# A change to a kernel

A Trainium2 kernel in Tile. Each change is traced through the code before it is run; then its result is given, and at the end why.

## The inputs

From the reference program:

~~~python
D_MODEL = 1024
BATCH = 1
SEQ = 1024
DEPTH = 2
PLE_DIM = 256
SB_HEADS = 8
SB_HEAD_DIM = 64
SB_WIDTH = SB_HEADS * SB_HEAD_DIM
RW_HEADS = 8
RW_HEAD_DIM = 64
RW_WIDTH = RW_HEADS * RW_HEAD_DIM
RW_DECAY_LORA = 64
RW_AAA_LORA = 64
RW_GATE_LORA = 160
RW_GN_EPS = 64e-5
RW_IN = 3 * RW_WIDTH + RW_DECAY_LORA + RW_AAA_LORA + RW_GATE_LORA
HYB_IN = 3 * SB_WIDTH + RW_IN
HYB_OUT = SB_WIDTH + RW_WIDTH
MLA_HEADS = 16
MLA_NOPE = 64
MLA_ROPE = 32
MLA_V = 64
MLA_Q_RANK = 384
MLA_KV_RANK = 256
MLA_DOWN = MLA_Q_RANK + MLA_KV_RANK + MLA_ROPE
ROPE_THETA = 10000.0
FFN_DIM = 2816
CONV_WIDTH = 3
Q_BLOCK = 128
NORM_EPS = 1e-6
N_EVEN = (DEPTH + 1) // 2
N_ODD = DEPTH // 2
kernel_name = "hybrid_sb_rwkv7_mla_convglu"
F32 = jnp.float32
~~~

The reference program's inputs, by name, type and shape:

~~~text
x: float32 [1, 1024, 1024]
p: float32 [2, 1, 1024, 256]
positions: int32 [1, 1024]
attn_norm: float32 [2, 1024]
ffn_norm: float32 [2, 1024]
ffn_w_in: float32 [2, 1024, 5632]
ffn_conv_w: float32 [2, 3, 2816]
ffn_conv_b: float32 [2, 2816]
ffn_w_out: float32 [2, 2816, 1024]
ple_w_proj: float32 [2, 256, 1024]
ple_norm: float32 [2, 1024]
ple_gate_norm: float32 [2, 1024]
ple_w_gate: float32 [2, 1024, 1024]
hyb_w_in: float32 [1, 1024, 3360]
hyb_w_out: float32 [1, 1024, 1024]
rw_mu: float32 [1, 1824]
rw_w0: float32 [1, 512]
rw_w2: float32 [1, 64, 512]
rw_a0: float32 [1, 512]
rw_a2: float32 [1, 64, 512]
rw_g2: float32 [1, 160, 512]
rw_k_k: float32 [1, 512]
rw_k_a: float32 [1, 512]
rw_r_k: float32 [1, 8, 64]
rw_ln_w: float32 [1, 512]
rw_ln_b: float32 [1, 512]
mla_w_down: float32 [1, 1024, 672]
mla_q_norm: float32 [1, 384]
mla_kv_norm: float32 [1, 256]
mla_w_uq: float32 [1, 384, 1536]
mla_w_ukv: float32 [1, 256, 2048]
mla_w_o: float32 [1, 1024, 1024]
final_norm: float32 [1024]
~~~

## The kernel

This version passes the check below. Parts that the changes do not touch are left out, as marked.

~~~python
from contextlib import ExitStack
import numpy as np
import concourse.bacc as bacc
import concourse.bass as bass
import concourse.tile as tile
from concourse import mybir
from concourse.bass_utils import run_bass_kernel_spmd
from concourse.masks import make_identity
F32 = mybir.dt.float32
R = mybir.dt.float32r
I32 = mybir.dt.int32
BF = mybir.dt.bfloat16
AF = mybir.ActivationFunctionType
OP = mybir.AluOpType
AX = mybir.AxisListType
PSUM = bass.MemoryType.PSUM
P = 128
S = 1024
D = 1024
KD = D // P
BW = 512
NBLK = S // BW
FFN = 2816
NFT = FFN // P
NORM_EPS = 1e-6
GN_EPS = 64e-5
HEADS = 8
PAIRS = HEADS // 2
CH = 64
NCH = S // CH
LEAD = 0.8
AHEAD = 2
WAIT = 3
SB_COST = PAIRS * KD * (KD + 1) // 2
DECAY_C = float(np.exp(-0.5))
MLA_H = 16
QR = 384
KVR = 256
ROPE_HALF = 16
MLA_SCALE = 1.0 / float(np.sqrt(96.0))
COLS = {}
def _col_layout():
    at = 0
    for name, n in (
        ("attn_norm0", 8), ("attn_norm1", 8), ("ffn_norm0", 8), ("ffn_norm1", 8),
        ("ple_norm0", 8), ("ple_norm1", 8), ("ple_gate_norm0", 8), ("ple_gate_norm1", 8),
        ("final_norm", 8),
        ("conv_b0", NFT), ("conv_b1", NFT),
        ("conv_w00", NFT), ("conv_w01", NFT), ("conv_w02", NFT),
        ("conv_w10", NFT), ("conv_w11", NFT), ("conv_w12", NFT),
        ("mu_r", 4), ("mu_k", 4), ("mu_v", 4), ("mu_l", 1), ("mu_g", 2),
        ("w0", 4), ("a0", 4), ("k_k", 4), ("k_a", 4), ("r_k", 4), ("ln_w", 8), ("ln_b", 4),
        ("q_norm", 3), ("kv_norm", 2), ("inv_freq", 1), ("rope_sign", 1),
    ):
        COLS[name] = (at, n)
        at += n
    return at
NCOLS = _col_layout()
class Trunk:
    def __init__(self, ctx, tc, t):
        self.ctx, self.tc, self.nc, self.t = ctx, tc, tc.nc, t
    def constants(self):
        nc, tc = self.nc, self.tc
        cp = self.ctx.enter_context(tc.tile_pool(name="const", bufs=1))
        self.cols = cp.tile([P, NCOLS], F32, name="cols")
        nc.sync.dma_start(out=self.cols, in_=self.t["cols"])
        self.ident = cp.tile([P, P], F32, name="ident")
        make_identity(nc, self.ident)
        self.ones = cp.tile([P, P], F32, name="ones")
        nc.vector.memset(self.ones, 1.0)
        self.eps = cp.tile([P, 2], F32, name="eps")
        nc.vector.memset(self.eps[:, 0:1], NORM_EPS)
        nc.vector.memset(self.eps[:, 1:2], GN_EPS)
        self.identb = cp.tile([P, P], BF, name="identb")
        nc.vector.tensor_copy(out=self.identb, in_=self.ident)
        self.causal, self.before = [cp.tile([P, P], BF, name=n) for n in ("causal", "before")]
        for m, sign, cmp in ((self.causal, 1, OP.is_ge), (self.before, -1, OP.is_gt)):
            nc.vector.memset(m, 0.0)
            nc.gpsimd.affine_select(out=m, in_=m, pattern=[[sign, P]], base=0, channel_multiplier=-sign, compare_op=cmp, fill=-1e30)
    def col(self, name, i=0):
        at, n = COLS[name]
        return self.cols[:, at + i:at + i + 1]
    def sumsq_step(self, pool, acc, src, first):
        nc = self.nc
        if first:
            nc.scalar.activation(out=acc, in_=src, func=AF.Square)
        else:
            sq = pool.tile([P, BW], F32, name="sq", bufs=2)
            nc.scalar.activation(out=sq, in_=src, func=AF.Square)
            nc.vector.tensor_tensor(out=acc, in0=acc, in1=sq, op=OP.add)
    def rms_from(self, pool, psum, acc, n, out):
        nc = self.nc
        ps = psum.tile([P, BW], F32, name="mm")
        nc.tensor.matmul(ps, lhsT=self.ones, rhs=acc, start=True, stop=True)
        sd = pool.tile([P, BW], F32, name="sd", bufs=1)
        nc.scalar.activation(out=sd, in_=ps, func=AF.Sqrt, scale=1.0 / n, bias=self.eps[:, 0:1])
        nc.vector.reciprocal(out=out, in_=sd)
    def split(self, hi, lo, src, eng=None):
        nc = self.nc
        nc.scalar.copy(out=hi, in_=src)
        (eng or nc.gpsimd).tensor_tensor(out=lo, in0=src, in1=hi, op=OP.subtract)
    def split_scaled(self, hi, lo, src, g):
        nc = self.nc
        nc.scalar.activation(out=hi, in_=src, func=AF.Copy, scale=g)
        nc.vector.scalar_tensor_tensor(out=lo, in0=src, scalar=g, in1=hi, op0=OP.mult, op1=OP.subtract)
    def weights(self, wp, src, kt, m, tag="", rawbufs=None, bufs=None):
        nc = self.nc
        raw = wp.tile([P, kt, m], F32, name="wraw" + tag, bufs=rawbufs or self.wbufs[0])
        nc.sync.dma_start(out=raw, in_=src)
        bufs = bufs or self.wbufs[1]
        hi = wp.tile([P, kt, m], R, name="whi" + tag, bufs=bufs)
        lo = wp.tile([P, kt, m], R, name="wlo" + tag, bufs=bufs)
        self.split(hi, lo, raw)
        return hi, lo
    def mm3(self, ps, terms, first=True, last=True):
        nc = self.nc
        seq = []
        for (wh, wl), (xh, xl) in terms:
            seq += [(wh, xh), (wh, xl), (wl, xh)]
        for i, (w, x) in enumerate(seq):
            nc.tensor.matmul(ps, lhsT=w, rhs=x, start=first and i == 0, stop=last and i == len(seq) - 1)
    def linears(self, wp, pm, xs, jobs, major=False, before=None):
        ws = []
        for src, kt, m, evac in jobs:
            kp = min(kt, 4)
            ws.append([(k, kp, self.weights(wp, src[:, k:k + kp], kp, m)) for k in range(0, kt, kp)])
        blocks = [[b] for b in range(NBLK)] if major or len(jobs) > 1 else [range(NBLK)]
        for bl in blocks:
            got = []
            for (src, kt, m, evac), pieces in zip(jobs, ws):
                ps = {b: pm.tile([P, BW], F32, name="mm") for b in bl}
                for i, (k0, kp, (wh, wl)) in enumerate(pieces):
                    for b in bl:
                        xh, xl = xs[b]
                        self.mm3(ps[b][:m], [((wh[:, k], wl[:, k]), (xh[:, k0 + k], xl[:, k0 + k])) for k in range(kp)],
                                 first=i == 0, last=i == len(pieces) - 1)
                got.append((evac, ps))
            for b in bl:
                if before:
                    before(b)
                for evac, ps in got:
                    evac(b, ps[b])
    def operand(self, pool):
        return [(pool.tile([P, KD, BW], R, name="xh", bufs=NBLK), pool.tile([P, KD, BW], R, name="xl", bufs=NBLK))
                for b in range(NBLK)]
    def norm_split(self, pool, psum, h, xs, gname, row):
        accs, rb = [], []
        for b, (xh, xl) in enumerate(xs):
# ... lines 149 to 151 left out
            acc = row.tile([P, BW], F32, name="row")
# ... lines 153 to 155 left out
        def rms(b):
            rb.append(row.tile([P, BW], F32, name="row"))
            self.rms_from(pool, psum, accs[b], D, rb[b])
        return rb, rms
    def open_tail(self, ctx):
        tc = self.tc
        self.wbufs = 3, 6
        self.xp = ctx.enter_context(tc.tile_pool(name="x", bufs=NBLK))
        self.wp = ctx.enter_context(tc.tile_pool(name="w", bufs=2))
        self.sp = ctx.enter_context(tc.tile_pool(name="s", bufs=2))
        self.row = ctx.enter_context(tc.tile_pool(name="row", bufs=6))
        self.pm = ctx.enter_context(tc.tile_pool(name="mm", bufs=8, space=PSUM))
    def block_tile(self, i, dtype=F32):
        return self.mp.tile([P, BW], dtype, name="mh" if i % 2 == 0 else "ml", bufs=8)
# ... lines 170 to 176 left out
        def job(f):
            def ev(b, ps):
                bs = slice(b * BW, (b + 1) * BW)
                nc.vector.tensor_tensor(out=h[:, f, bs], in0=h[:, f, bs], in1=ps, op=OP.add)
            return t[name][f], KD, P, ev
        self.in_groups(xs, [job(f) for f in range(KD)])
    def in_groups(self, xs, jobs, head=3, tail=3, before=None):
        n = len(jobs)
        cuts = [0, head] + list(range(head + 1, n - tail + 1)) + [n]
        for a, b in zip(cuts, cuts[1:]):
            if a < b:
                self.linears(self.wp, self.pm, xs, jobs[a:b], before=None if a else before)
    def conv_glu(self, h, layer):
# ... lines 190 to 195 left out
        def gate_up(i):
            gt = sp.tile([P, 2 + S], F32, name="gt")
# ... lines 198 to 200 left out
            def gate(b, ps):
                nc.vector.tensor_tensor(out=gt[:, 2 + b * BW:2 + (b + 1) * BW], in0=ps, in1=rb[b], op=OP.mult)
            def up(b, ps):
                o = b * BW
                u = sp.tile([P, BW], F32, name="u")
                nc.vector.tensor_tensor(out=u, in0=ps, in1=rb[b], op=OP.mult)
                c0 = sp.tile([P, BW], F32, name="c0")
# ... lines 208 to 217 left out
        for c in range(NFT // group):
# ... lines 219 to 232 left out
            for b in range(NBLK):
                bs = slice(b * BW, (b + 1) * BW)
                for f in range(KD):
                    ps = pm.tile([P, BW], F32, name="mm")
# ... lines 237 to 239 left out
    def ple(self, h, layer):
        nc, t = self.nc, self.t
        wp, sp, pm = self.wp, self.sp, self.pm
        ph = [sp.tile([P, S], R, name="ph", tag="gt") for k in range(2)]
        pl = [[sp.tile([P, BW], R, name="pl", tag=("u", "c0")[k]) for b in range(NBLK)] for k in range(2)]
        for b in range(NBLK):
            bs = slice(b * BW, (b + 1) * BW)
            for k in range(2):
                praw = wp.tile([P, BW], F32, name="praw", tag="wraw", bufs=self.wbufs[0])
# ... lines 249 to 251 left out
        eacc = [self.row.tile([P, BW], F32, name="row") for b in range(NBLK)]
        for f in range(KD):
            wh, wl = self.weights(wp, t["ple_w_proj"][layer, f], 2, P)
            for b in range(NBLK):
                bs = slice(b * BW, (b + 1) * BW)
                ps = pm.tile([P, BW], F32, name="mm")
# ... lines 258 to 263 left out
        def before(b):
            rms(b)
            eb.append(self.row.tile([P, BW], F32, name="row"))
            self.rms_from(sp, pm, eacc[b], D, eb[b])
        def job(f):
            def ev(b, ps):
                bs = slice(b * BW, (b + 1) * BW)
                g = sp.tile([P, BW], F32, name="g", tag="u")
                nc.vector.tensor_tensor(out=g, in0=ps, in1=rb[b], op=OP.mult)
                nc.scalar.activation(out=g, in_=g, func=AF.Sigmoid)
                nc.vector.scalar_tensor_tensor(out=e[f][b], in0=e[f][b], scalar=self.col(f"ple_norm{layer}", f),
                                               in1=eb[b], op0=OP.mult, op1=OP.mult)
                nc.vector.tensor_tensor(out=g, in0=g, in1=e[f][b], op=OP.mult)
                nc.vector.tensor_tensor(out=h[:, f, bs], in0=h[:, f, bs], in1=g, op=OP.add)
            return t["ple_w_gate"][layer, f], KD, P, ev
        self.in_groups(xs, [job(f) for f in range(KD)], before=before)
    def final(self, h, out):
        nc, sp = self.nc, self.sp
        for b in range(NBLK):
            bs = slice(b * BW, (b + 1) * BW)
            acc = self.row.tile([P, BW], F32, name="row")
            r = self.row.tile([P, BW], F32, name="row")
# ... lines 286 to 293 left out
    def rope_tables(self, sp, cosb, sinb, ssgn):
# ... lines 295 to 304 left out
        half_pi = sp.tile([P, 1], F32, name="half_pi", bufs=1)
        nc.vector.memset(half_pi, float(np.pi / 2))
        for b in range(NBLK):
            bs = slice(b * BW, (b + 1) * BW)
            pos = sp.tile([P, BW], I32, name="pos", tag="u")
            nc.sync.dma_start(out=pos, in_=t["positions"][0:1, bs].to_broadcast((P, BW)))
            ang = sp.tile([P, BW], F32, name="ang", tag="u")
            nc.vector.tensor_copy(out=ang, in_=pos)
            nc.vector.tensor_scalar(out=ang, in0=ang, scalar1=self.col("inv_freq"), scalar2=None, op0=OP.mult)
            k = sp.tile([P, BW], F32, name="turns", tag="c0")
# ... lines 315 to 324 left out
    def mla_front(self, ctx, h, close_h):
        nc, tc, t = self.nc, self.tc, self.t
        wp, sp, pm, row = self.wp, self.sp, self.pm, self.row
        cosb, sinb = [sp.tile([P, S], F32, name=n, tag="gt") for n in ("cosb", "sinb")]
# ... lines 329 to 333 left out
        cp = ctx.enter_context(tc.tile_pool(name="mla_c", bufs=1, side="right"))
        qn = [cp.tile([P, 3, S], R, name=f"qn{i}") for i in range(2)]
        kvn = [cp.tile([P, 2, S], R, name=f"kvn{i}") for i in range(2)]
        krope = cp.tile([P, S], R, name="krope")
        def down(c, accs, f, src):
            def ev(b, ps):
                nc.vector.tensor_tensor(out=c[f][b], in0=ps, in1=rb[b], op=OP.mult)
                self.sumsq_step(sp, accs[b], c[f][b], f == 0)
            return t["mla_w_down"][src], KD, P, ev
        lat = []
        for nt in (3, 2):
            lat.append(([[self.block_tile(b) for b in range(NBLK)] for f in range(nt)],
                        [row.tile([P, BW], F32, name="row") for b in range(NBLK)]))
        def rotated(b, ps):
            bs = slice(b * BW, (b + 1) * BW)
            kr = self.block_tile(b)
            nc.vector.tensor_tensor(out=kr[64:], in0=ps[64:], in1=rb[b][64:], op=OP.mult)
            t1 = sp.tile([P, BW], F32, name="t1", tag="u")
            t2 = sp.tile([P, BW], F32, name="t2", tag="c0")
            nc.vector.tensor_tensor(out=t1[64:96], in0=kr[64:96], in1=cosb[64:96, bs], op=OP.mult)
            nc.vector.tensor_tensor(out=t2[64:96], in0=kr[96:128], in1=ssgn[b][96:128], op=OP.mult)
            nc.vector.tensor_tensor(out=t1[64:96], in0=t1[64:96], in1=t2[64:96], op=OP.add)
            self.split(krope[64:96, bs], krope[96:128, bs], t1[64:96], eng=nc.vector)
# ... lines 357 to 359 left out
        for (c, accs), dst, gname in zip(lat, (qn, kvn), ("q_norm", "kv_norm")):
            nt = len(c)
            for b in range(NBLK):
                bs = slice(b * BW, (b + 1) * BW)
                r = row.tile([P, BW], F32, name="row")
# ... lines 365 to 370 left out
    def mla_rope(self, qn, cosb, sinb):
# ... lines 372 to 374 left out
        for g in range(2):
            ws = [self.weights(wp, t["mla_w_uq"][8 + 2 * g + j], 3, P) for j in range(2)]
            for b in range(NBLK):
                bs = slice(b * BW, (b + 1) * BW)
                pr = []
                for wh, wl in ws:
                    ps = pm.tile([P, BW], F32, name="mm")
                    self.mm3(ps, [((wh[:, k], wl[:, k]), (qn[0][:, k, bs], qn[1][:, k, bs])) for k in range(3)])
                    pr.append(ps)
                a = [sp.tile([P, BW], F32, name=f"ra{j}", tag=("u", "c0")[j % 2]) for j in range(4)]
# ... lines 385 to 397 left out
    def mla_attention(self, qn, kvn, krope, qrope):
        nc, tc, t = self.nc, self.tc, self.t
        with ExitStack() as ctx:
            cp = ctx.enter_context(tc.tile_pool(name="at_c", bufs=1))
            wp = ctx.enter_context(tc.tile_pool(name="at_w", bufs=2))
            sp = ctx.enter_context(tc.tile_pool(name="at_s", bufs=2))
            qp = ctx.enter_context(tc.tile_pool(name="at_q", bufs=4))
            vp = ctx.enter_context(tc.tile_pool(name="at_v", bufs=2))
            pm = ctx.enter_context(tc.tile_pool(name="at_p", bufs=3, space=PSUM))
            ps_ = ctx.enter_context(tc.tile_pool(name="at_ps", bufs=3, space=PSUM))
            po = ctx.enter_context(tc.tile_pool(name="at_po", bufs=2, space=PSUM))
            mask = cp.tile([P, BW], F32, name="mask")
# ... lines 410 to 412 left out
            kh = [cp.tile([P, S], R, name=f"kh{i}") for i in range(4)]
            kl = [cp.tile([P, S], R, name=f"kl{i}") for i in range(4)]
# ... lines 415 to 419 left out
            def prep(p):
                if p % 2 == 0:
                    v = vp.tile([P, KD, 4 * 64], F32, name="v")
                    wh, wl = self.weights(wp, t["mla_w_uv"][p // 2], 2, 256, tag="v", rawbufs=1, bufs=1)
                    for tt in range(KD):
                        ts = slice(tt * P, (tt + 1) * P)
                        ps = pm.tile([P, BW], F32, name="mm")
# ... lines 427 to 429 left out
                qh = [qp.tile([P, S], R, name="qh") for e in range(2)]
                ql = [qp.tile([P, S], R, name="ql") for e in range(2)]
# ... lines 432 to 435 left out
                for (w, kt, src, dh, dl) in ((t["mla_w_uk"][p], 2, kvn, [kh[i] for i in ki], [kl[i] for i in ki]),
                                             (t["mla_w_uq"][p], 3, qn, qh, ql)):
                    wh, wl = self.weights(wp, w, kt, P, tag="q", rawbufs=2, bufs=2)
                    for b in range(NBLK):
                        bs = slice(b * BW, (b + 1) * BW)
                        ps = pm.tile([P, BW], F32, name="mm")
# ... lines 442 to 446 left out
                for e in range(2):
                    mx = sp.tile([P, 8, 2], F32, name="mx")
                    nm = sp.tile([P, 8], F32, name="nm")
                    for i in range(8):
                        for c in range(i // 4 + 1):
                            n = BW if c < i // 4 else (i % 4 + 1) * P
                            ps = pm.tile([P, BW], F32, name="mm")
# ... lines 454 to 457 left out
                            else:
                                junk = sp.tile([P, BW], mybir.dt.bfloat16, name="junk", bufs=1)
# ... lines 460 to 463 left out
                    pt = pm.tile([P, BW], F32, name="mm")
                    nc.tensor.transpose(out=pt[:8, :P], in_=nm, identity=self.ident)
                    nmr = sp.tile([P, P], R, name="nmr")
# ... lines 467 to 469 left out
            def attend(p):
                qh, ql, ki = q[p]
                v = vg[p // 2]
                for b in range(NBLK):
                    nj = 4 * (b + 1)
                    op_ = po.tile([P, BW], F32, name="o")
                    acc = [sp.tile([P, BW], F32, name=f"acc{e}") for e in range(2)]
                    w0 = [None, None]
                    for j in range(nj):
# ... lines 479 to 483 left out
                        for e in range(2):
                            s = ps_.tile([P, BW], F32, name="s")
# ... lines 486 to 490 left out
                            w = sp.tile([P, BW], F32, name="w", bufs=6)
# ... lines 492 to 506 left out
                    den = pm.tile([P, BW], F32, name="mm")
                    for e in range(2):
                        nc.tensor.matmul(den[64 * e:64 * e + 64], lhsT=self.ones[:, :64], rhs=acc[e], start=True, stop=True)
                    rec = sp.tile([P, BW], F32, name="rec")
# ... lines 511 to 519 left out
    def hybrid_constants(self, ctx):
        nc, tc, t = self.nc, self.tc, self.t
        cp = ctx.enter_context(tc.tile_pool(name="hconst", bufs=1))
        self.hc = c = {}
        c["omu"] = cp.tile([P, 19], F32, name="omu")
# ... lines 525 to 528 left out
        c["block"] = cp.tile([P, P], F32, name="block")
# ... lines 530 to 532 left out
        for name, cmp in (("after", OP.is_gt), ("from", OP.is_ge)):
            c[name] = m = cp.tile([P, CH], F32, name=name)
# ... lines 535 to 538 left out
        c["rk"] = cp.tile([P, PAIRS, P], F32, name="rk")
        for p in range(PAIRS):
            nc.vector.tensor_scalar(out=c["rk"][:, p], in0=c["block"], scalar1=self.col("r_k", p), scalar2=None, op0=OP.mult)
        c["egc"] = cp.tile([P, NCH, PAIRS], F32, name="egc")
# ... lines 543 to 547 left out
    def hybrid(self, h, close_h, open_blocks):
        with ExitStack() as ctx:
            self.hybrid_constants(ctx)
            self.hybrid_in(h, close_h)
            open_blocks()
            o = [[self.block_tile(b) for b in range(NBLK)] for k in range(KD)]
            self.hybrid_mix(o)
        return o
    def hybrid_in(self, h, close_h):
        nc, tc, t, hc, hd = self.nc, self.tc, self.t, self.hc, self.hd
        with ExitStack() as ctx:
            xp = ctx.enter_context(tc.tile_pool(name="hy_x", bufs=1))
            wp = ctx.enter_context(tc.tile_pool(name="hy_w", bufs=2))
            sp = ctx.enter_context(tc.tile_pool(name="hy_s", bufs=1))
            pm = ctx.enter_context(tc.tile_pool(name="hy_p", bufs=4, space=PSUM))
            pk = ctx.enter_context(tc.tile_pool(name="hy_pk", bufs=1, space=PSUM))
            pa = ctx.enter_context(tc.tile_pool(name="hy_pa", bufs=2, space=PSUM))
            row = ctx.enter_context(tc.tile_pool(name="hy_row", bufs=4))
            self.wbufs = 2, 3
            xs = self.operand(xp)
            lora = xp.tile([P, S], F32, name="lora")
            rb, rms = self.norm_split(sp, pm, h, xs, "attn_norm0", row)
            close_h()
            hc["keep"] = xp.tile([P, BW // CH, CH], F32, name="keep")
            nc.vector.memset(hc["keep"], 1.0)
            nc.vector.memset(hc["keep"][:, :, 0:1], 0.0)
            hc["wa"] = xp.tile([P, 512], F32, name="wa")
            nc.sync.dma_start(out=hc["wa"], in_=t["rw_wa"])
            tp = ctx.enter_context(tc.tile_pool(name="hy_t", bufs=1, side="right"))
            def mixed(src, m, mu, omu, done, first=False):
                pf = sp.tile([P, 1 + S], F32, name="pf", bufs=1)
                nc.vector.memset(pf[:m, 0:1], 0.0)
                def ev(b, ps):
                    o = b * BW
                    nc.vector.tensor_tensor(out=pf[:m, 1 + o:1 + o + BW], in0=ps[:m], in1=rb[b][:m], op=OP.mult)
                    part = sp.tile([P, BW], F32, name="part", tag="sq", bufs=2)
                    nc.scalar.activation(out=part[:m], in_=pf[:m, 1 + o:1 + o + BW], func=AF.Copy, scale=omu[:m])
                    out = done(b)
                    nc.vector.scalar_tensor_tensor(out=out[:m], in0=pf[:m, o:o + BW], scalar=mu[:m], in1=part[:m],
                                                   op0=OP.mult, op1=OP.add)
                self.linears(wp, pm, xs, [(src, KD, m, ev)], first, before=rms if first else None)
            mixed(t["hyb_w_in"][0], P, self.col("mu_l"), hc["omu"][:, 12:13], lambda b: lora[:, b * BW:(b + 1) * BW], first=True)
            nc.scalar.activation(out=lora[0:64], in_=lora[0:64], func=AF.Tanh)
            def rwkv(p):
                tiles = {}
                for j, (name, off) in enumerate((("r", 0), ("k", 4), ("v", 8))):
                    got = []
                    def done(b):
                        got.append(tp.tile([P, BW], F32, name="x" + name, bufs=2 if name == "v" else 4))
                        return got[-1]
                    mixed(t["hyb_w_in"][1 + 3 * p + j], P, self.col("mu_" + name, p), hc["omu"][:, off + p:off + p + 1], done)
                    tiles[name] = got
                for b in range(NBLK):
                    self.rwkv_prepare(tp, pk, pa, lora, p, b, tiles["v"][b], tiles["r"][b], tiles["k"][b])
            def gate_in():
                got = [[], []]
                for j, m in enumerate((P, 32)):
                    w = t["hyb_w_in"][1 + 3 * PAIRS] if m == P else t["hyb_w_gl"]
                    def done(b):
                        got[j].append(tp.tile([P, BW], F32, name="xg", tag="xr", bufs=4))
                        return got[j][-1]
                    mixed(w, m, self.col("mu_g", j), hc["omu"][:, 13 + j:14 + j], done)
                raw, gh, gl, raw1 = [tp.tile([P, 512], F32 if n[0] == "r" else R, name="g2" + n, tag="xk", bufs=4)
# ... lines 611 to 615 left out
                gs = tp.tile([P, 512], R, name="g2s", tag="xv", bufs=2)
                nc.scalar.copy(out=gs[:96], in_=raw1[:96])
                nc.vector.tensor_tensor(out=gs[32:64], in0=raw1[32:64], in1=gs[32:64], op=OP.subtract)
                for b in range(NBLK):
# ... lines 620 to 622 left out
                    xh, xl = [tp.tile([P, BW], R, name="sg" + n, tag="sg", bufs=2) for n in "hl"]
                    xs1 = tp.tile([P, BW], R, name="sgs", tag="a", bufs=2)
# ... lines 625 to 628 left out
                    for p in range(PAIRS):
                        cols = slice(p * P, (p + 1) * P)
                        ps = pa.tile([P, BW], F32, name="aux")
                        self.mm3(ps, [((gh[:, cols], gl[:, cols]), (xh, xl))], last=False)
                        nc.tensor.matmul(ps, lhsT=gs[:96, cols], rhs=xs1[:96], start=False, stop=True)
                        out = tp.tile([P, BW], F32, name="gate", tag="em", bufs=2)
                        nc.scalar.copy(out=out, in_=ps)
                        nc.sync.dma_start(out=hd["gate"][p, :, b * BW:(b + 1) * BW], in_=out)
            def stick(p):
                for j, name in enumerate(("sq", "sk", "sv")):
                    def ev(b, ps):
                        bs = slice(b * BW, (b + 1) * BW)
                        st = tp.tile([P, BW], F32, name="st", bufs=2)
                        nc.vector.scalar_tensor_tensor(out=st, in0=ps, scalar=0.125 if name == "sq" else 1.0, in1=rb[b],
                                                       op0=OP.mult, op1=OP.mult)
                        if name == "sv":
                            tr = pa.tile([P, BW], F32, name="aux")
                            for i in range(4):
                                nc.tensor.transpose(out=tr[:, i * P:(i + 1) * P], in_=st[:, i * P:(i + 1) * P], identity=self.ident)
                            st = tp.tile([P, BW], F32, name="stv", tag="vs", bufs=2)
                            nc.scalar.copy(out=st, in_=tr)
                            nc.sync.dma_start(out=hd[name][p, :, bs], in_=st)
                        else:
                            hl = [tp.tile([P, BW], R, name="st" + x) for x in "hl"]
# ... lines 653 to 669 left out
    def rwkv_prepare(self, tp, pk, pa, lora, p, b, v, r, k):
        nc, hc, hd = self.nc, self.hc, self.hd
        bs = slice(b * BW, (b + 1) * BW)
        n = BW // CH
        ch = lambda x: x.rearrange("p (c t) -> p c t", t=CH)
        cols = slice(p * P, (p + 1) * P)
        def temp(name, shape=None, bufs=1):
            return tp.tile(shape or [P, BW], F32, name=name, bufs=bufs)
        tr = pa.tile([P, BW], F32, name="aux")
# ... lines 679 to 688 left out
        for i, (dst, bias) in enumerate(((sg, "w0"), (a, "a0"))):
            rows = slice(64 * i, 64 * i + 64)
            ps = pa.tile([P, BW], F32, name="aux")
# ... lines 692 to 698 left out
        nc.vector.memset(ep[:, :, 0:1], 1.0)
        nc.scalar.activation(out=ep[:, :, 1:], in_=ch(gs), func=AF.Exp, scale=-DECAY_C)
        nc.scalar.activation(out=em, in_=gs, func=AF.Exp, scale=DECAY_C)
        nc.vector.tensor_copy(out=hc["egc"][:, b * n:(b + 1) * n, p], in_=ep[:, :, CH])
# ... lines 703 to 706 left out
        ps = pa.tile([P, BW], F32, name="aux")
        nc.tensor.matmul(ps, lhsT=hc["block"], rhs=sq, start=True, stop=True)
        nc.vector.tensor_scalar(out=sq, in0=ps, scalar1=1e-24, scalar2=None, op0=OP.max)
        nc.vector.reciprocal(out=sq, in_=sq)
        nc.vector.scalar_tensor_tensor(out=sq, in0=k, scalar=kk, in1=sq, op0=OP.mult, op1=OP.mult)
        nc.vector.tensor_tensor(out=ch(ar[:, 0]), in0=ch(sq), in1=ep[:, :, 0:CH], op=OP.mult)
        nc.vector.tensor_tensor(out=ch(ar[:, 1]), in0=ch(r), in1=ep[:, :, 1:], op=OP.mult)
        nc.vector.scalar_tensor_tensor(out=sg, in0=k, scalar=kk, in1=a, op0=OP.mult, op1=OP.mult)
        for e, rows in enumerate((slice(0, 64), slice(64, 128))):
            nc.gpsimd.tensor_tensor(out=bk[rows, :, 2 * e], in0=ch(sg)[rows], in1=ch(em)[rows], op=OP.mult)
        kn = temp("kn")
        nc.scalar.activation(out=kn, in_=a, func=AF.Identity, scale=self.col("k_a", p), bias=hc["omu"][:, 15 + p:16 + p])
        nc.vector.tensor_tensor(out=kn, in0=kn, in1=k, op=OP.mult)
        nc.gpsimd.tensor_tensor(out=bk[:, :, 1], in0=ch(kn), in1=ch(em), op=OP.mult)
        nc.vector.tensor_tensor(out=kn, in0=kn, in1=r, op=OP.mult)
        ps = pa.tile([P, BW], F32, name="aux")
        nc.tensor.matmul(ps, lhsT=hc["rk"][:, p], rhs=kn, start=True, stop=True)
        bv = tp.tile([P, BW], F32, name="bv", tag="sq")
# ... lines 725 to 732 left out
        for e in range(2):
            rows = slice(64 * e, 64 * e + 64)
            ps = pa.tile([P, BW], F32, name="aux")
            for c in range(n):
                nc.tensor.transpose(out=ps[:, c * CH:(c + 1) * CH], in_=bk[rows, c, e:e + 2].rearrange("p a t -> p (a t)"),
                                    identity=self.ident[rows, rows])
            (nc.vector.tensor_copy if e else nc.scalar.copy)(out=bks[:, e], in_=ch(ps))
            nc.sync.dma_start(out=hd["bk"][p, e, :, bs], in_=bks[:, e].rearrange("p c t -> p (c t)"))
        for c0 in range(0, n, 4):
# ... lines 742 to 745 left out
            for e in range(2):
                rows, other = slice(64 * e, 64 * e + 64), slice(64 - 64 * e, 128 - 64 * e)
                ps = pk.tile([P, 4, P], F32, name=f"pk{e}")
# ... lines 749 to 759 left out
    def rwkv_invert(self, tp, g):
        nc, hd = self.nc, self.hd
        H = CH // 2
        la = tp.tile([P, H, H], F32, name="la")
        x = tp.tile([P, H, H], F32, name="xinv")
# ... lines 765 to 773 left out
        for s in range(H - 1):
            m, w = H - 1 - s, s + 1
            tmp = tp.tile([P, H * H // 4], F32, name="itmp", bufs=2)
            prod = tmp[:, :m * w].rearrange("p (a b) -> p a b", b=w)
            nc.vector.tensor_tensor(out=prod, in0=la[:, s, s + 1:].unsqueeze(2).to_broadcast((P, m, w)),
                                    in1=x[:, s:s + 1, 0:w].to_broadcast((P, m, w)), op=OP.mult)
            nc.vector.tensor_tensor(out=x[:, s + 1:, 0:w], in0=x[:, s + 1:, 0:w], in1=prod, op=OP.subtract)
        xt = tp.tile([P, H, H], F32, name="xinvt", tag="la")
        nc.vector.tensor_copy(out=xt, in_=x.rearrange("p a b -> p b a"))
        xd = self.tc.dram_tile([2, P, H * H], F32, name=f"xinv{g}")
        for i, src in enumerate((x, xt)):
            nc.sync.dma_start(out=xd[i], in_=src.rearrange("p a b -> p (a b)"))
        return xd
    def rwkv_merge(self, tp, pa, g, xd):
        nc, hd = self.nc, self.hd
        H = CH // 2
        for p in range(2):
            full = tp.tile([P, NCH, CH], F32, name="xfull")
            a21 = tp.tile([P, NCH, H], F32, name="a21")
            x1 = tp.tile([P, NCH, H], F32, name="x1")
            px = tp.tile([P, NCH, H], F32, name="px")
            for e in range(2):
                row = 64 * e
                nc.gpsimd.memset(full[row + H:row + 2 * H, :, 0:H], 0.0)
                nc.sync.dma_start(out=a21[row:row + H], in_=hd["at"][2 * g + p, row:row + H].rearrange("s (c t) -> s c t", t=CH)[:, :, H:])
                for b in range(2):
                    lane = ((p * 2 + e) * 2 + b) * NCH
                    part = xd[:, lane:lane + NCH].rearrange("i c (s t) -> i s c t", t=H)
                    nc.sync.dma_start(out=full[row + H * b:row + H * b + H, :, H * b:H * b + H], in_=part[1])
                    if b == 0:
                        nc.sync.dma_start(out=x1[row:row + H], in_=part[0])
            for e in range(2):
                top, bot = slice(64 * e, 64 * e + H), slice(64 * e + H, 64 * e + 2 * H)
                ps = pa.tile([P, NCH, H], F32, name="aux")
                for c in range(NCH):
                    nc.tensor.matmul(ps[bot, c], lhsT=a21[top, c], rhs=x1[top, c], start=True, stop=True)
                nc.scalar.copy(out=px[bot], in_=ps[bot])
                ps = pa.tile([P, NCH, H], F32, name="aux")
                for c in range(NCH):
                    nc.tensor.matmul(ps[top, c], lhsT=px[bot, c], rhs=full[bot, c, H:], start=True, stop=True)
                nc.scalar.activation(out=full[top, :, H:], in_=ps[top], func=AF.Copy, scale=-1.0)
            nc.sync.dma_start(out=hd["xt"][2 * g + p], in_=full.rearrange("p c t -> p (c t)"))
    def hybrid_mix(self, o):
        tc = self.tc
        with ExitStack() as ctx:
            rp = ctx.enter_context(tc.tile_pool(name="rw_p", bufs=1))
            pc = ctx.enter_context(tc.tile_pool(name="rw_ps", bufs=1, space=PSUM))
            pz = ctx.enter_context(tc.tile_pool(name="mix_z", bufs=2, space=PSUM))
            pw = ctx.enter_context(tc.tile_pool(name="mix_w", bufs=2, space=PSUM))
            y = rp.tile([P, NCH, PAIRS, 64], F32, name="y")
            chain = self.rwkv_chain(ctx, pc, y)
            first, second = self.stick_breaking(ctx, pz, pw, o)
            finish = self.rwkv_out(ctx, pw, y, o)
            units = [(p, i, e) for p in range(PAIRS) for i in range(KD) for e in range(2)]
            total = sum(i + 1 for _, i, _ in units)
            done, steps, due = 0, 0, []
            for n, unit in enumerate(units):
                if n == 0:
                    for u in units[:AHEAD]:
                        first(*u)
                if n + AHEAD < len(units):
                    first(*units[n + AHEAD])
                done += unit[1] + 1
                while steps < 3 * NCH and steps * total * LEAD < done * 3 * NCH:
                    next(chain)
                    steps += 1
                    if steps % (3 * NCH // NBLK) == 0:
                        next(finish)
                        due.append(n + WAIT)
                second(*unit)
                if due and n >= due[0]:
                    next(finish)
                    due.pop(0)
            for _ in finish:
                pass
    def rwkv_chain(self, ctx, pp, y):
        nc, tc, hc, hd = self.nc, self.tc, self.hc, self.hd
        W = 2
        wp = ctx.enter_context(tc.tile_pool(name="rc_w", bufs=2))
        sp = ctx.enter_context(tc.tile_pool(name="rc_s", bufs=2))
        zp = ctx.enter_context(tc.tile_pool(name="rc_z", bufs=1))
        rho = [zp.tile([P, 2, PAIRS, W, CH], F32, name=f"rho{i}") for i in range(2)]
        xbd = [zp.tile([P, PAIRS, W, P], F32, name=f"xbd{i}") for i in range(2)]
        for z in rho + xbd:
            nc.gpsimd.memset(z, 0.0)
        halves = even, odd = slice(0, 64), slice(64, 128)
        def stacks(c):
            st = sp.tile([P, 2, 2, PAIRS, 64], F32, name="stacks", bufs=3)
            for e, rows in enumerate((odd, even)):
                src = hd["vr"][:, rows, c * CH:(c + 1) * CH].rearrange("q p i -> p q i")
                for j in range(2):
                    nc.sync.dma_start(out=st[rows, j, e], in_=src)
            return st[:, 0], st[:, 1]
        def window(c):
            ts = slice(c * CH, (c + W) * CH)
            i = (c // W) % 2
            rv, qq, bk = [wp.tile([P, 2, PAIRS, W, CH], F32, name=n) for n in ("rv", "qq", "bk")]
            for dst, n in ((rv, "rv"), (bk, "bk"), (qq, "qq")):
                for e in range(2):
                    nc.sync.dma_start(out=dst[:, e], in_=hd[n][:, e, :, ts].rearrange("q p (c t) -> p q c t", t=CH))
            for e, rows in enumerate(halves):
                nc.sync.dma_start(out=rho[i][rows, e], in_=hd["rho"][:, rows, ts].rearrange("q p (c t) -> p q c t", t=CH))
                for d in range(W):
                    nc.sync.dma_start(out=xbd[i][rows, :, d, rows],
                                      in_=hd["xt"][:, rows, (c + d) * CH:(c + d + 1) * CH].rearrange("q p t -> p q t"))
            return rv, qq, bk, rho[i], xbd[i]
        sv, uv = stacks(0)
        ahead = window(0)
        nc.vector.memset(sv[even, 0], 0.0)
        nc.vector.memset(sv[odd, 1], 0.0)
        for c in range(NCH):
            w = c % W
            if w == 0:
                rv, qq, bk, rh, xb = ahead
                if c + W < NCH:
                    ahead = window(c + W)
            ps = pp.tile([P, PAIRS, 64], F32, name="ch", bufs=2)
            for p in range(PAIRS):
                for e in range(2):
                    nc.tensor.matmul(ps[halves[e], p], lhsT=rv[:, e, p, w], rhs=sv[:, e, p], start=True, stop=True)
            rs = sp.tile([P, PAIRS, 64], F32, name="rs")
            nc.scalar.activation(out=rs, in_=ps, func=AF.Copy, scale=-1.0)
            yield
            ps = pp.tile([P, PAIRS, 64], F32, name="ch", bufs=2)
            for p in range(PAIRS):
                nc.tensor.matmul(ps[:, p], lhsT=xb[:, p, w], rhs=rs[:, p], start=True, stop=True)
            nc.scalar.copy(out=uv[even, 0], in_=ps[even])
            nc.scalar.copy(out=uv[odd, 1], in_=ps[odd])
            yield
            if c + 1 < NCH:
                nsv, nuv = stacks(c + 1)
                ps = pp.tile([P, PAIRS, 64], F32, name="ch", bufs=2)
                for p in range(PAIRS):
                    for e in range(2):
                        nc.tensor.matmul(ps[halves[e], p], lhsT=bk[:, e, p, w], rhs=uv[:, e, p], start=True, stop=True)
                for e, rows in enumerate(halves):
                    nc.vector.tensor_tensor(out=nsv[rows, e], in0=ps[rows], in1=sv[rows, e], op=OP.add)
                    nc.vector.tensor_tensor(out=nsv[rows, e], in0=nsv[rows, e],
                                            in1=hc["egc"][rows, c].unsqueeze(2).to_broadcast((64, PAIRS, 64)), op=OP.mult)
            py = pp.tile([P, PAIRS, 64], F32, name="py", bufs=1)
            for p in range(PAIRS):
                for e in range(2):
                    out = py[halves[1 - e], p]
                    nc.tensor.matmul(out, lhsT=rh[:, e, p, w], rhs=sv[:, e, p], start=True, stop=False)
                    nc.tensor.matmul(out, lhsT=qq[:, e, p, w], rhs=uv[:, e, p], start=False, stop=True)
            nc.scalar.copy(out=y[:, c], in_=py)
            if c + 1 < NCH:
                sv, uv = nsv, nuv
            yield
    def rwkv_out(self, ctx, pw, y, o):
        nc, tc, t, hc, hd = self.nc, self.tc, self.t, self.hc, self.hd
        sp = ctx.enter_context(tc.tile_pool(name="ro_s", bufs=1))
        G, n = 4, BW // CH
        bc = lambda x: x.unsqueeze(3).to_broadcast((P, G, PAIRS, 64))
        for b in range(NBLK):
            bs = slice(b * BW, (b + 1) * BW)
            groups = [slice(c, c + G) for c in range(b * n, (b + 1) * n, G)]
            def load(p):
                got = []
                for name in ("bv", "gate"):
                    got.append(sp.tile([P, BW], F32, name=name, bufs=2))
                    nc.sync.dma_start(out=got[-1], in_=hd[name][p, :, bs])
                return got
            ahead = [load(p) for p in range(2)]
            stat = sp.tile([P, 2, NCH, PAIRS], F32, name="stat")
            mean, var = stat[:, 0], stat[:, 1]
            for cs in groups:
                nc.vector.tensor_reduce(out=mean[:, cs], in_=y[:, cs], axis=AX.X, op=OP.add)
                nc.vector.tensor_scalar(out=mean[:, cs], in0=mean[:, cs], scalar1=1.0 / 64, scalar2=None, op0=OP.mult)
                nc.vector.tensor_tensor(out=y[:, cs], in0=y[:, cs], in1=bc(mean[:, cs]), op=OP.subtract)
                for c in range(cs.start, cs.stop, 2):
                    sq = sp.tile([P, 2, PAIRS, 64], F32, name="gsq")
                    nc.scalar.activation(out=sq, in_=y[:, c:c + 2], func=AF.Square)
                    nc.vector.tensor_reduce(out=var[:, c:c + 2], in_=sq, axis=AX.X, op=OP.add)
            vs = var[:, b * n:(b + 1) * n]
            nc.scalar.activation(out=vs, in_=vs, func=AF.Sqrt, scale=1.0 / 64, bias=self.eps[:, 1:2])
            nc.vector.reciprocal(out=vs, in_=vs)
            for cs in groups:
                nc.vector.tensor_tensor(out=y[:, cs], in0=y[:, cs], in1=bc(var[:, cs]), op=OP.mult)
            yield
            for p in range(PAIRS):
                bv, gate = ahead[p]
                out = o[PAIRS + p][b]
                for cs in groups:
                    at = slice((cs.start - b * n) * CH, (cs.stop - b * n) * CH)
                    ps = pw.tile([P, G, P], F32, name="tr")
                    for i in range(G):
                        nc.tensor.transpose(out=ps[0:64, i], in_=y[:, cs.start + i, p], identity=self.ident)
                    for e, rows in enumerate((slice(0, 64), slice(64, 128))):
                        view = lambda x: x[rows, at].rearrange("p (c t) -> p c t", t=CH)
                        nc.vector.scalar_tensor_tensor(out=view(out), in0=ps[0:64, :, 64 - 64 * e:128 - 64 * e],
                                                       scalar=self.col("ln_w", 2 * p + e)[0:64], in1=view(bv),
                                                       op0=OP.mult, op1=OP.add)
                nc.gpsimd.tensor_tensor(out=out, in0=out, in1=gate, op=OP.mult)
                if p + 2 < PAIRS:
                    ahead.append(load(p + 2))
            yield
    def stick_breaking(self, ctx, pz, pw, o):
        nc, tc, hd = self.nc, self.tc, self.hd
        sp = ctx.enter_context(tc.tile_pool(name="sb_s", bufs=2))
        po = ctx.enter_context(tc.tile_pool(name="sb_o", bufs=1, space=PSUM))
        zero = sp.tile([P, 1], F32, name="zero", bufs=1)
        nc.gpsimd.memset(zero, 0.0)
        def load(p):
            v = sp.tile([P, KD, P], F32, name="v")
            nc.sync.dma_start(out=v, in_=hd["sv"][p].rearrange("s (c x) -> s c x", x=P))
            sets = []
            for e in range(2):
                rows = slice(64 * e, 64 * e + 64)
                q, kh, kl = [sp.tile([P, S], R, name=n, bufs=3) for n in ("q", "kh", "kl")]
                for i, half in enumerate((slice(0, 64), slice(64, 128))):
                    nc.sync.dma_start(out=q[half].bitcast(F32), in_=hd["sq"][p, i, rows])
                    nc.sync.dma_start(out=kh[half].bitcast(F32), in_=hd["sk"][p, 0, rows])
                    nc.sync.dma_start(out=kl[half].bitcast(F32), in_=hd["sk"][p, 1, rows])
                sets.append((q, kh, kl))
            return v, sets
        pairs = [load(0)]
        weights, outs = {}, {}
        def first(p, i, e):
            if (i, e) == (2, 0) and p + 1 < PAIRS:
                pairs.append(load(p + 1))
            q, kh, kl = pairs[p][1][e]
            ts = slice(i * P, (i + 1) * P)
            n = (i + 1) * P
            stay = sp.tile([P, S + 1], F32, name="stay", bufs=4)
            take = sp.tile([P, S], F32, name="take", bufs=4)
            nc.vector.memset(stay[:, n:n + 1], 1.0)
            for c in range(0, n, BW):
                m = min(BW, n - c)
                z = pz.tile([P, BW], F32, name="z")
                nc.tensor.matmul(z[:, :m], lhsT=q[:, ts], rhs=kh[:, c:c + m], start=True, stop=False)
                if c + m == n:
                    nc.tensor.matmul(z[:, m - P:m], lhsT=self.identb, rhs=self.before, start=False, stop=False)
                nc.tensor.matmul(z[:, :m], lhsT=q[:, ts], rhs=kl[:, c:c + m], start=False, stop=True)
                nc.scalar.activation(out=stay[:, c:c + m], in_=z[:, :m], func=AF.Sigmoid, scale=-1.0)
                nc.scalar.activation(out=take[:, c:c + m], in_=z[:, :m], func=AF.Sigmoid)
            nc.vector.tensor_tensor_scan(out=stay[:, 0:n][:, ::-1], data0=stay[:, 0:n][:, ::-1], data1=zero.to_broadcast((P, n)),
                                         initial=1.0, op0=OP.mult, op1=OP.add)
            nc.vector.tensor_tensor(out=take[:, :n], in0=take[:, :n], in1=stay[:, 1:n + 1], op=OP.mult)
            weights[p, i, e] = take
        def second(p, i, e):
            take = weights.pop((p, i, e))
            w = sp.tile([P, KD, P], F32, name=f"wt{e}", bufs=1)
            for c in range(0, i + 1, 4):
                m = min(4, i + 1 - c)
                tr = pw.tile([P, 4, P], F32, name="tr")
                for j in range(m):
                    nc.tensor.transpose(out=tr[:, j], in_=take[:, (c + j) * P:(c + j + 1) * P], identity=self.ident)
                nc.scalar.copy(out=w[:, c:c + m], in_=tr[:, :m])
            outs[e] = w
            if e:
                v = pairs[p][0]
                out = po.tile([P, P], F32, name="o")
                for j in range(i + 1):
                    for h in range(2):
                        nc.tensor.matmul(out[64 * h:64 * h + 64], lhsT=v[:, j, 64 * h:64 * h + 64], rhs=outs[h][:, j],
                                         start=j == 0, stop=j == i)
                nc.vector.tensor_copy(out=o[p][i // 4][:, i % 4 * P:i % 4 * P + P], in_=out)
        return first, second
    def pool_tile(self, ctx, name, side):
        pool = ctx.enter_context(self.tc.tile_pool(name=name, bufs=1, side=side))
        return pool.tile([P, KD, S], F32, name=name)
    def open_blocks(self):
        self.mp = self.ctx.enter_context(self.tc.tile_pool(name="blocks", bufs=8, side="right"))
    def run(self):
        nc, t = self.nc, self.t
        self.constants()
        def load(src):
            def into(h):
                for b in range(NBLK):
                    bs = slice(b * BW, (b + 1) * BW)
                    for k in range(KD):
                        nc.sync.dma_start(out=h[:, k, bs], in_=src[:, k, bs])
            return into
        with ExitStack() as c_x:
            x = self.pool_tile(c_x, "x", "right")
            load(t["x"])(x)
            o = self.hybrid(x, c_x.close, self.open_blocks)
        with ExitStack() as c_mla:
            with ExitStack() as c_h, ExitStack() as c_tail:
                h = self.pool_tile(c_h, "h", "right")
                self.open_tail(c_tail)
                self.out_proj("hyb_w_out", o, load(t["x"]), h)
                self.conv_glu(h, 0)
                self.ple(h, 0)
                hd = self.tc.dram_tile([P, KD, S], F32, name="hd")
                for b in range(NBLK):
                    bs = slice(b * BW, (b + 1) * BW)
                    for k in range(KD):
                        nc.sync.dma_start(out=hd[:, k, bs], in_=h[:, k, bs])
                front = self.mla_front(c_mla, h, c_h.close)
            o = self.mla_attention(*front)
        h = self.pool_tile(self.ctx, "h1", "right")
        self.open_tail(self.ctx)
        self.out_proj("mla_w_o", o, load(hd), h)
        self.conv_glu(h, 1)
        self.ple(h, 1)
        self.final(h, t["out"])
INPUTS = ("x", "p", "positions", "cols", "ffn_w_in", "ffn_w_out", "ple_w_proj", "ple_w_gate", "hyb_w_in", "hyb_w_gl", "hyb_w_out",
          "rw_wa", "rw_g2", "mla_w_down", "mla_w_uq", "mla_w_uk", "mla_w_uv", "mla_w_o")
def _blocks(w, cols=P):
    k, m = w.shape
    return np.ascontiguousarray(w.reshape(k // P, P, m // cols, cols).transpose(2, 1, 0, 3))
def _feat(v):
    return v.reshape(-1, P).T
def layout(inputs):
    g = {k: np.asarray(v) for k, v in inputs.items()}
    a = {}
    a["x"] = np.ascontiguousarray(g["x"][0].T.reshape(KD, P, S).transpose(1, 0, 2))
    a["p"] = np.ascontiguousarray(g["p"][:, 0].transpose(0, 2, 1).reshape(2, 2, P, S).transpose(0, 2, 1, 3))
    a["ffn_w_in"] = np.stack([_blocks(w) for w in g["ffn_w_in"]])
    a["ffn_w_out"] = g["ffn_w_out"]
    a["ple_w_proj"] = np.stack([_blocks(w) for w in g["ple_w_proj"]])
    a["ple_w_gate"] = np.stack([_blocks(w) for w in g["ple_w_gate"]])
    cols = np.zeros((P, NCOLS), np.float32)
    def put(name, v):
        at, n = COLS[name]
        cols[:, at:at + n] = _feat(v)
# ... lines 1092 to 1126 left out
    put("inv_freq", np.tile(inv, P // ROPE_HALF))
    put("rope_sign", np.tile(np.repeat(np.float32([-1.0, 1.0]), ROPE_HALF), P // 32))
# ... lines 1129 to 1142 left out
def kernel(**inputs):
    arrays = layout(inputs)
    nc = bacc.Bacc("TRN2", target_bir_lowering=False, num_devices=1)
    t = {n: nc.dram_tensor(f"in_{n}", arrays[n].shape, mybir.dt.from_np(arrays[n].dtype), kind="ExternalInput").ap() for n in INPUTS}
    t["out"] = nc.dram_tensor("out_0", (P, KD, S), F32, kind="ExternalOutput").ap()
    with tile.TileContext(nc) as tc, ExitStack() as ctx:
        Trunk(ctx, tc, t).run()
    r = run_bass_kernel_spmd(nc, [{f"in_{n}": arrays[n] for n in INPUTS}], core_ids=[0])
    out = r.results[0]["out_0"]
    return np.ascontiguousarray(out.transpose(1, 0, 2).reshape(D, S).T)[None]
~~~

## The check

Each version is built for the chip and then run in the instruction-level simulator with its race detector on. The run must end, and the outputs must be finite and agree with the reference within bounds. A version can fail by a data race, a semaphore race, a deadlock, NaN or inf, wrong values, a read of memory that it has not written, or a refusal by the build. The simulator fills memory that was never written with NaN and refuses most reads of bytes that still belong to an earlier tile. Tile gives a tile its slot at its first write; tiles of one tag take their slots in the order in which the code first writes them, while other ready work may be reordered; a deadlock over slots is found when the kernel is built.

## Change 1, to the kernel above

~~~diff
--- before.py
+++ after.py
@@ -28,9 +28,9 @@
 PAIRS = HEADS // 2
 CH = 64
 NCH = S // CH
-LEAD = 0.8
+LEAD = 1.1
 AHEAD = 2
-WAIT = 3
+WAIT = 8
 SB_COST = PAIRS * KD * (KD + 1) // 2
 DECAY_C = float(np.exp(-0.5))
 MLA_H = 16
~~~

### Trace

1. The diff has one hunk, in the module constants.
- `LEAD = 0.8` becomes `1.1`. It is used only in the `while` condition of `hybrid_mix`, which paces `next(chain)` against the attention units.
- `WAIT = 3` becomes `8`. It is used only in `due.append(n + WAIT)`, which sets when the second half of a `finish` block is emitted.
- No shape, tag, bank or pool size changes. What moves is the emission order and count of the instructions of `rwkv_chain` (tags "ch", "py", "stacks", "rv", "qq", "bk", "rs"; tile `y`) and of `rwkv_out` (tags "stat", "gsq", "bv", "gate", and "tr" in `pw`).

2. Constants of the loop: `units` has 4 · 8 · 2 = 64 entries. `total` is the sum of i + 1, which is 4 · 2 · 36 = 288. `3 * NCH` is 48. The condition is `steps < 48 and steps * 288 * LEAD < done * 48`.

3. First trips under 1.1. At n = 0, `done` is 1: 0 < 48 holds, so step 1 runs; then 316.8 < 48 fails. At n = 1, `done` is 2: 316.8 < 96 fails. The chain starts as before and then moves more slowly. Its producers and consumers stay in generator order, so a slower pace alone cannot break its chunk-to-chunk order.

4. Middle trip: `steps % 24 == 0` needs step 24, issued once 23 · 316.8 = 7286.4 < 48 · done, so `done` ≥ 152. Two pairs give 144 by n = 31; pair 2 adds 2 for i = 0 (146), 4 for i = 1 (150), then 3 at n = 36 (153). Step 24 therefore runs at n = 36.
 Has block 0 of `y` been written then? `nc.scalar.copy(out=y[:, c], in_=py)` lies before the third `yield` of chunk c, so it is issued in step 3c + 3. Chunk 7 is issued in step 24, and `next(finish)` follows it. Block 0 covers chunks 0 to 7, all written in program order first.

5. WAIT: `due` gets 36 + 8 = 44. At n = 44, `if due and n >= due[0]` is met and the second half of block 0 runs. Can the longer wait jam slots? `ahead` holds two "bv" and two "gate" tiles with `bufs=2`, filling the tags until that second half, and nothing else uses those tags meanwhile. The next `load` comes as `ahead.append(load(p + 2))`, after the reads of pair p are issued. "stat" has one slot, and block 1's tile comes after block 0's last use. The `o` tiles are 16, eight in each of two tags with `bufs=8`, so none waits for a slot. This part closes.

6. Last trip: n = 63 gives `done` = 288. The condition becomes `steps * 1.1 < 48`. At 43, 47.3 < 48 holds and step 44 is issued; at 44, 48.4 < 48 fails. Does the loop then end with `steps` at 44? With 0.8 the bound was 48 / 0.8 = 60, so `steps < 48` was the limit and all steps ran. Here the pacing term is the limit, and `done` never exceeds 288.

7. Is the rest of the chain drained elsewhere? After the loop there is only `for _ in finish:` with `pass`. That exhausts `rwkv_out`, not `chain`. No other `next(chain)` stands in the printed `hybrid_mix`, so steps 45 to 48 are never emitted.

8. What the missing steps would write: step 44 is the second part of chunk 14 (steps 43, 44, 45). Step 45 would write `y[:, 14]`; step 48 would write `y[:, 15]`. Both slices have no writer. Their only other writes are in-place ones in `rwkv_out`, which read the slice first.

9. Who reads them? `steps % 24` reaches zero only at 24, so block 1 is emitted wholly by the final drain. Its groups are `slice(8, 12)` and `slice(12, 16)`. The second issues `nc.vector.tensor_reduce(out=mean[:, cs], in_=y[:, cs], ...)` over chunks 12 to 15. Half of that operand, 2 · 4 · 64 · 4 = 2048 bytes per partition, was never written as `y`.

10. What lies in those bytes? `y` comes from `rw_p`, opened after `hybrid_in` closed its pools, so the region may well hold a former tile's data, or else the NaN fill. A stale read is refused at that instruction. Either way the first cause is the read itself, before any comparison of values.

11. Remaining places: abandoning the generator leaves no half-emitted matmul group, since step 44 ends after both `uv` copies. The last `window(14)` was already loaded at chunk 12, and chunk 14's tiles merely lose their later readers. No added wait is left without its signal, so a deadlock does not follow from these lines.

12. Weighing: the WAIT change closes. The LEAD change leaves four chain steps out on every schedule, and block 1's reduction consumes two chunks of `y` without a writer. The forecast is a refused read of unwritten or stale bytes, with NaN as the weaker alternative.

Verdict before the run: it reads memory that it has not written, or goes out of bounds (chance of passing: 2 in 100).

### Result

The version read memory that it had not written, or went out of bounds.

~~~text
RuntimeError: Attempt to read data for sbuf tensor y_4030 (id: 601) accessed memory that's potentially conflicting with
  - xh_161 (line 144, 
~~~

## Trying a fix

Steps 6 to 10 found this. The message, cut after "line 144", names y_4030, the `y` read in `rwkv_out`, and xh_161, an operand tile of closed `hy_x`. `LEAD = 1.1` leaves chain steps 45 to 48 unissued; they must precede the final drain of `finish`.

~~~diff
--- before.py
+++ after.py
@@ -845,4 +845,6 @@
                     next(finish)
                     due.pop(0)
+            for _ in chain:
+                pass
             for _ in finish:
                 pass
~~~

The added loop issues steps 45 to 48, so `y[:, 14]` and `y[:, 15]` are written before block 1 reads them; both constants stay changed. No tile or pool is added. Block 0's second half has already run at n = 44, and the drain of `finish` supplies both halves of block 1. The remaining risk is a slot or ordering conflict from the late chain tail, but its tiles keep their generator order, so it weighs little. Chance of passing: 95 in 100.

The patched version passed the check.

The pass confirms that draining `chain` ahead of `finish` cures the fault, with `LEAD = 1.1` and `WAIT = 8` both kept; the patched version was not run on a chip. No explicit wait is added. With `LEAD = 1.1` and the drain, an overlap in emission order that the kernel before the change had is given up: steps 45 to 48 and both halves of block 1 follow the last attention unit. `LEAD` itself is the other place to mend. The pass does not test the two constants separately.

## Why change 1 failed

The rule that decides is that every slice of `y` needs a writer before its read. The read here is the last `tensor_reduce` into `mean` in `rwkv_out`, which takes chunks 12 to 15 whether or not `rwkv_chain` has finished. A full chain inside the loop needs 47 · LEAD < 48. Before the change 47 · 0.8 = 37.6 met that, so no drain of `chain` was needed.

On a chip (not run) two chunks of the chain would be missing and leftover bytes would enter the output, so harm follows from the code.

The trace in hindsight. The forecast was right. Steps 6 and 7 decided it, and both hold. Recounting step 24 at n = 36, the second half of block 0 at n = 44, and the 2048 bytes agrees. The result settles the doubt of step 10: the bytes held a former tile. Step 5 closes `WAIT` from the code. The failing version got past the build, where a deadlock over slots is found, and the patched version passes with 8; both agree with it. No trace step rests on left-out lines for the verdict.

To carry over. When a constant that paces a generator by a ratio is raised, evaluate the loop condition at its last trip and check that the generator is exhausted there or drained afterwards, before anything reads what its last steps write.
